# A change to a kernel

A Trainium2 kernel in raw Bass. Each change is traced through the code before it is run; then its result is given, and at the end why.

## The inputs

From the reference program:

~~~python
D_MODEL = 1024
BATCH = 1
SEQ = 512
DEPTH = 1
D_MIX = D_MODEL
D_MLSTM = D_MIX // 2
D_POOL = D_MIX - D_MLSTM
N_MLSTM_HEADS = 4
HEAD_DIM = D_MLSTM // N_MLSTM_HEADS
POOL_WINDOWS = (2, 4, 8, 16)
N_POOL_GROUPS = len(POOL_WINDOWS)
POOL_GROUP_DIM = D_POOL // N_POOL_GROUPS
N_DIRS = 2
N_GATE_COLS = N_DIRS * 2 * N_MLSTM_HEADS
D_IN_PROJ = 4 * D_MLSTM + N_GATE_COLS + D_POOL
D_FF = 4 * D_MODEL
CHUNK = 128
EPS = 1e-6
SSD_EXPAND = 2
D_INNER = SSD_EXPAND * D_MODEL
SSD_HEAD_DIM = 64
SSD_HEADS = D_INNER // SSD_HEAD_DIM
SSD_GROUPS = 4
SSD_HEADS_PER_GROUP = SSD_HEADS // SSD_GROUPS
SSD_STATE = 128
SSD_CONV = 4
SSD_CHUNK = 128
SSD_CONV_DIM = D_INNER + 2 * SSD_GROUPS * SSD_STATE
MLA_HEADS = 16
MLA_Q_LORA = 256
MLA_KV_LORA = 128
MLA_NOPE = 64
MLA_ROPE = 32
MLA_QK_DIM = MLA_NOPE + MLA_ROPE
MLA_V_DIM = 64
MLA_WIDTH = MLA_HEADS * MLA_V_DIM
ROPE_THETA = 10000.0
ATTN_Q_BLOCK = 128
D_FF_2 = 2816
FFN_CONV = 3
NORM_EPS = 1e-6
OFF_Z = D_INNER
def setup_inputs(seed=0):
    out = dict(first_inputs(seed))
    for name, value in second_inputs(seed + 1).items():
        if name != "x":
            out[name + "_2"] = value
    return out
def setup_inputs(seed=0):
    import zlib
    import numpy as np
    out = dict(_drawn_inputs(seed))
    spreads = {}
    factors = {'b_igate': 8.0,
     'g_head': 4.433,
     'norm_mix_g_2': 3.298,
     'conv_ssd_b_2': 4.123,
     'ssd_norm_g_2': 19.63,
     'q_a_norm_g_2': 8.0,
     'kv_a_norm_g_2': 8.0,
     'q_norm_g_2': 8.0,
     'k_norm_g_2': 8.0,
     'gate_b_2': 8.0,
     'norm_ffn_g_2': 11.54,
     'conv_ffn_b_2': 12.9,
     'd_skip_2': 42.096}
    for name, (base, spread) in spreads.items():
        noise = np.random.default_rng([zlib.crc32(name.encode()), seed]).standard_normal(out[name].shape)
        drawn = base * np.exp(spread * noise) if base else spread * noise
        out[name] = __import__('jax').numpy.asarray(drawn.astype(out[name].dtype))
    for name, factor in factors.items():
        out[name] = (out[name] * factor).astype(out[name].dtype)
    return out
~~~

## The kernel

This version passes the check below. Parts that the changes do not touch are left out, as marked.

~~~python
import numpy as np
import concourse.bass as bass
import concourse.mybir as mybir
P = 128
S = 512
D = 1024
KT = D // P
TOK = S // P
EPS = 1e-6
H1, DH = 4, 128
G1 = 36
WINDOWS = (2, 4, 8, 16)
# ... lines 13 to 37 left out
SLAB0, SLABS, FREED, PLACE, _freed, _freed_wide = {}, {}, {}, [], 0, 2
# ... lines 39 to 42 left out
        FREED[_name], _freed_wide = _freed_wide, _freed_wide + _n
    elif _name not in OWN_BANKS:
        FREED[_name], _freed = _freed, _freed + 2 * _n
# ... lines 46 to 48 left out
COLS, N_COLS = {}, 0
# ... lines 50 to 53 left out
    COLS[_name] = N_COLS
    N_COLS += _n
SH1, SC1, GT1, SH2, SC2, GT2 = (8 * n for n in range(6))
def build(nc, x_d, slabs_d, ada_d, cols_d, gate_w_d, pool_w_d, consts_d, inv_d, rope_d, qkg_d, out_d):
# ... lines 58 to 60 left out
    K = 1024
    def at(name, shape, dt, offset):
        return nc.alloc_sbuf_tensor_at(name, [P] + shape, dt, offset=base + offset)
# ... lines 64 to 68 left out
    h_hi, h_lo = h[:, 0:KT, :], h[:, KT:, :]
    A = 96 * K
    Z = A + 106 * K
    cols = at("cols", [N_COLS], f32, Z)
# ... lines 73 to 75 left out
    mask16_made = at("mask16_made", [2, P], bf16, A + 103 * K)
    ident16, causal16 = mask16[:, 0, :], mask16[:, 1, :]
# ... lines 78 to 84 stand in the diff
    kr_col = at("kr_col", [TOK, ROPE], f32, Z + 5312)
    sq = at("sq", [2, S], f32, A + 93 * K)
    rs = at("rs", [S], f32, A + 97 * K)
    t0 = at("t0", [S], f32, A + 99 * K)
    t1 = at("t1", [S], f32, A + 101 * K)
    UW = S + 2 * PAD
# ... lines 91 to 99 stand in the diff
    v1 = at("v1", [TOK, H1, DH + 1], f32, V1)
    u = at("u", [4, UW], f32, U)
    og = at("og", [4, S], f32, OG)
# ... lines 103 to 108 left out
    gw = at("gw", [KT, P], f32, A + 77 * K)
    gw_hi = at("gw_hi", [KT, P], f32r, A + 81 * K)
    gw_lo = at("gw_lo", [KT, P], f32r, A + 85 * K)
# ... lines 112 to 168 left out
    q_scale = at("q_scale", [2 * TOK, HU], f32, 15 * K + 512)
    stat = at("stat", [2, 3, HU], f32, 15 * K + 768)
# ... lines 171 to 176 stand in the diff
    pt = [at(f"pt_{n}", [1280], f32, (85, 90)[n] * K) for n in range(2)]
    mx = at("mx", [2, 3, TOK], f32, 95 * K + 768)
# ... lines 179 to 187 left out
    banks = [nc.alloc_psum_tensor(f"bank{n}", [P, S], f32) for n in range(8)]
    sems = {}
    def sem(name):
        if name not in sems:
            sems[name] = nc.alloc_semaphore(name)
        return sems[name]
# ... lines 194 to 202 left out
        def tell(self, ins, name, value):
            ins.then_inc(sem(name), 1)
            self.eng.wait_ge(sem(name), value)
# ... lines 206 to 222 left out
        first, wide = (P, a[:, 2 * P:]) if back else (7 * P, a[:, 0:8 * P])
# ... lines 224 to 235 left out
    first_banks, root_bank = [banks[n] for n in (4, 5)], banks[6]
# ... lines 237 to 248 left out
    block = nc.Block()
    with block:
        @block.sync
        def _(sp):
            sp.dma_start(cols[:], cols_d).then_inc(sem("cols_in"), 16)
# ... lines 254 to 263 stand in the diff
                if n == SLAB0["out"] + 1:
                    sp.wait_ge(sem("ada_used"), 3 * KT)
                    for k in range(0, KT, 4):
                        sp.dma_start(x[:, k:k + 4, :], x_d[:, k:k + 4, :]).then_inc(sem("x_in"), 16)
                if n == SLAB0["xbc"] + 1:
                    sp.wait_ge(sem("bank_free_wide"), FREED["ff2b"] + KT)
                    sp.dma_start(spill_x, x[:]).then_inc(sem("x_spilled"), 16)
                if n >= SLOTS:
                    sp.wait_ge(sem("tile_done"), 2 * (n - SLOTS) + 2)
                if n == SLAB0["mla"] + 3:
                    sp.wait_ge(sem("p3_made"), TOK * QH)
                    sp.wait_ge(sem("x_spilled"), 16)
                    for k in range(0, KT, 4):
                        sp.dma_start(x[:, k:k + 4, :], spill_x[:, k:k + 4, :]).then_inc(sem("x_back"), 16)
# ... lines 278 to 284 left out
            for m in range(KT):
                sp.wait_ge(sem("x_final"), m + 1)
                sp.dma_start(out_d[:, m, :], x[:, m, :]).then_inc(sem("out_sent"), 16)
            sp.wait_ge(sem("out_sent"), 16 * KT)
# ... lines 289 to 295 stand in the diff
                act.wait_ge(sem("tile_done"), 2 * SLAB0[name] + t + 1)
            def free(ins, name, t):
                do.tell(ins, "bank_free", FREED[name] + t + 1)
            def weight_head(n):
                act.wait_ge(sem(f"raw_in{n % SLOTS}"), 16 * (n // SLOTS) + 16)
# ... lines 301 to 332 stand in the diff
                    act.wait_ge(sem("h_scaled"), n)
                    src = (t0, t1)[k % 2]
                    if shift is None:
                        do.tell(fn(place[:, k, :], src[:], ACT.Copy), "h_head", n)
                    else:
                        do.tell(fn(place[:, k, :], src[:], ACT.Identity, bias=mod[:, shift + k:shift + k + 1]), "h_head", n)
            def unscaled_head(stage, m, place, gain_col, added):
                act.wait_ge(sem(added[0]), added[1] + m + 1)
# ... lines 341 to 377 stand in the diff
                free(fn(v1[:, 2 * m:2 * m + 2, 2 * c:2 * c + 2, 0:DH],
                        banks[m][:].rearrange("p (t h e) -> p t h e", t=2, h=2), ACT.Copy), name, m)
# ... lines 380 to 391 left out
            weight_head(4)
            query_key("q_1", 0)
# ... lines 394 to 399 stand in the diff
                act.wait_ge(sem("bc1_done"), n + 1)
# ... lines 401 to 409 left out
            for n in range(2 * H1):
# ... lines 411 to 418 left out
                        act.wait_ge(sem("ada_used"), 21)
# ... lines 420 to 428 left out
                if n == 3:
                    act.wait_ge(sem("ada_used"), 18)
# ... lines 431 to 441 left out
            for head in range(H1):
                act.wait_ge(sem("head_gated"), head + 1)
                do.tell(fn(y_hi[:, head, :], (t0, t1)[head % 2][:], ACT.Copy, scale=half_gain[:, head:head + 1]), "y_head", head + 1)
            for n in range(SLAB0["out"] + 2, SLAB0["out"] + 6):
# ... lines 446 to 452 stand in the diff
                    tile_ready(name, t)
# ... lines 454 to 456 left out
                    if t % 2:
                        weight_head(SLAB0[name] + t // 2 + 2)
                for n in range(8):
# ... lines 460 to 466 stand in the diff
            heads(3, place=h3_hi)
            root_copy(2)
            act.wait_ge(sem("bank_free"), FREED["misc"] + 2)
# ... lines 470 to 551 left out
                tile_ready("gates", t)
                if t == 0:
                    act.wait_ge(sem("bank_free"), FREED["gates"])
# ... lines 555 to 585 left out
            def unit_out(n):
                queries, c, tok = n < 8, n // 4 % 2, n % 4
                act.wait_ge(sem("heads_turned"), n + 1)
                for half in range(2):
                    h0 = 8 * c + 4 * half
                    ins = fn((q2 if queries else k2)[0:QK, h0:h0 + 4, P * tok:P * tok + P],
                             turned_banks(n)[half][0:QK, :].rearrange("p (h t) -> p h t", h=4), ACT.Copy,
                             scale=nope_gain if queries else 1.0)
# ... lines 594 to 634 left out
            for step in range(QH + 1):
                if step < QH:
# ... lines 637 to 639 left out
                    for i, lo, hi, used in spans(1):
                        act.wait_ge(sem("max_made"), TOK * hd + i + 1)
                        do.tell(fn(p3[hd % 2][:, used:used + hi], banks[i][:, 0:hi], ACT.Exp,
                                   scale=q_scale[:, TOK * (hd // HU) + i, hd % HU:hd % HU + 1],
                                   bias=mx[:, hd % 2, 1, i:i + 1], accum_out=mx[:, hd % 2, 2, i:i + 1]),
                                "p3_made", TOK * hd + i + 1)
                if step:
                    hd = step - 1
                    place = pt[hd % 2]
# ... lines 649 to 656 left out
            for n in range(8):
                weight_head(SLAB0["mla"] + n + 2)
# ... lines 659 to 665 stand in the diff
            act.wait_ge(sem("bank_free"), FREED["upa"] + 2)
            for name, pairs, down, rest in (("upa", range(16), "downa", 8), ("upb", range(16, UP_T), "downb", 2)):
                for pair in pairs:
                    if pair:
                        weight_head(SLAB0[name] + pair - pairs[0] + 2)
                        for m in range(2):
# ... lines 672 to 675 left out
                            free(fn(facc[:, m, :], up_banks[pair][m][:], ACT.Identity, scale=col("convf_w", TAPS_F * tile + TAPS_F - 1),
                                    bias=col("convf_b", tile)), name, t)
                    act.wait_ge(sem("fconv_done"), pair + 1)
                    do.tell(fn(fgate[:], facc[:, 0, :], ACT.Silu), "fgate_made", pair + 1)
                for n in range(rest):
                    weight_head(SLAB0[down] + n + 2)
# ... lines 682 to 688 stand in the diff
                dve.wait_ge(sem("w_head"), n + 1)
                part = slice(0, width(n))
                do.tell(dve.tensor_tensor(w_lo[:, n % SLOTS, part], raw[:, n % SLOTS, part], w_hi[:, n % SLOTS, part].bitcast(f32),
                                          ALU.subtract), "w_split", n + 1)
# ... lines 693 to 706 stand in the diff
                        between()
                    s = SLAB0[name] + (m if wide else m // 2)
                    dve.wait_ge(sem("tile_done"), 2 * s + (2 if wide else m % 2 + 1))
                    bank = banks[(2 if wide else 0) + m % 2]
                    if gate is None:
                        ins = dve.tensor_tensor(x[:, m, :], bank[:], x[:, m, :], ALU.add)
                    else:
                        ins = dve.scalar_tensor_tensor(x[:, m, :], bank[:], mod[:, gate + m:gate + m + 1], x[:, m, :],
                                                       ALU.mult, ALU.add)
                    free(ins, name, m, "bank_free_wide" if wide else "bank_free")
                    if total:
# ... lines 718 to 722 left out
                        else:
                            do(dve.tensor_tensor(square, x[:, m, :], x[:, m, :], ALU.mult))
                            if weighted is not None:
                                ins = dve.scalar_tensor_tensor(t0[:], square, weighted[:, m:m + 1], t0[:], ALU.mult, ALU.add)
# ... lines 727 to 730 left out
                            ins = dve.tensor_tensor(acc, acc, square, ALU.add)
# ... lines 732 to 735 left out
                    if unscaled is not None:
                        stage, place_hi, place_lo, gain_col = unscaled
                        first = KT * (stage - 3)
                        dve.wait_ge(sem("u_head"), first + m + 1)
                        do.tell(dve.scalar_tensor_tensor(place_lo[:, m, :], x[:, m, :], gain_col(m), place_hi[:, m, :].bitcast(f32),
                                                         ALU.mult, ALU.subtract), "u_ready", first + m + 1)
                    if (wide or m % 2) and not (total and m == KT - 1):
# ... lines 743 to 756 stand in the diff
                do(dve.tensor_tensor(mod[:, part].rearrange("p (i m) -> p i m", i=4), turned,
                                     cols[:, first:first + 16].rearrange("p (i m) -> p i m", i=4), ALU.add))
            def mod_gain(first, scale, name):
# ... lines 760 to 775 stand in the diff
                            "h_scaled", first + k + 1)
                scaled(0)
                for k in range(KT):
                    if k + 1 < KT:
                        scaled(k + 1)
                    dve.wait_ge(sem("h_head"), first + k + 1)
                    src, head = (t0, t1)[k % 2][:], place[0][:, k, :].bitcast(f32)
                    if shift is None:
                        ins = dve.tensor_tensor(place[1][:, k, :], src, head, ALU.subtract)
                    else:
                        ins = dve.scalar_tensor_tensor(place[1][:, k, :], src, mod[:, shift + k:shift + k + 1], head,
                                                       ALU.add, ALU.subtract)
                    do.tell(ins, "h_ready", first + k + 1)
                    if stage == 2 and k == 3:
                        weight_tail(slab + 1)
                if stage > 2:
                    weight_tail(slab + 2)
# ... lines 793 to 814 stand in the diff
            li, lf, r2, r3 = (rows[0:G1, n, :] for n in range(4))
# ... lines 816 to 844 left out
            do(dve.memset(pick1[:].bitcast(f32), 0.0))
# ... lines 846 to 852 stand in the diff
                place = p1[:, back, :]
# ... lines 854 to 861 left out
            def normalised(n):
# ... lines 863 to 872 left out
                for t in range(TOK):
                    out, num, scale = hm[:, t, head, :], halves[t // 2][:, t % 2, 0:DH], den_col[:, back, t:t + 1]
# ... lines 875 to 908 left out
            for head in range(H1):
                scale = head_scale[:, TOK * head:TOK * head + TOK].unsqueeze(2).to_broadcast([P, TOK, DH])
# ... lines 911 to 924 left out
            for head in range(H1):
                if head + 1 < H1:
                    head_gated(head + 1)
                head_tail(head)
            weight_tail(SLAB0["out"] + 1)
            mod_third(1)
            dve.wait_ge(sem("x_in"), 64)
            def last_third():
                mod_third(2)
                mod_gain(8, SC2, "g_ffn")
                do(dve.memset(pick[:].bitcast(f32), 0.0))
# ... lines 936 to 946 left out
            for half, (up, down) in enumerate((("ff1a", "ff2a"), ("ff1b", "ff2b"))):
                for t in range(16):
                    dve.wait_ge(sem("bank_free"), FREED[up] + t + 1)
# ... lines 950 to 964 left out
            dve.wait_ge(sem("bank_free"), FREED["misc"] + 4)
# ... lines 966 to 988 left out
            def dt_weighted(n):
                quad, tok = n // 4, n % 4
                dve.wait_ge(sem("xs_turned"), n + 1)
                scale = dt_col[:, tok, 8 * quad:8 * quad + 8].unsqueeze(2).to_broadcast([P, 8, SSD_P])
# ... lines 993 to 996 left out
                dve.wait_ge(sem("bank_free"), FREED["xbc"] + n + 1)
# ... lines 998 to 1179 left out
            for step in range(QH + 2):
                if step < QH:
                    hd = step
                    for half in range(2):
                        totals = mx[:, hd % 2, 2, 2 * half:2 * half + 2]
# ... lines 1185 to 1213 left out
            for up, pairs in (("upa", range(16)), ("upb", range(16, UP_T))):
                for pair in pairs:
                    place = pair - pairs[0]
                    if pair:
                        weight_tail(SLAB0[up] + place + 2)
                    for m in range(2):
                        dve.wait_ge(sem("bank_free"), FREED[up] + 2 * place + m + 1)
# ... lines 1221 to 1225 left out
                        for tap in range(TAPS_F - 1):
                            ins = dve.scalar_tensor_tensor(acc, pad[:, tap:tap + S], col("convf_w", TAPS_F * tile + tap),
# ... lines 1228 to 1237 left out
            for m in range(KT):
# ... lines 1239 to 1241 left out
                if m in (1, 3):
                    weight_tail(SLAB0["downb"] + m // 2 + 2)
# ... lines 1244 to 1250 stand in the diff
            pool.wait_ge(sem("inv_in"), 16)
            for g, size in enumerate(WINDOWS):
                pool.wait_ge(sem("bank_free"), FREED["u"] + g + 1)
# ... lines 1254 to 1265 left out
            pool.wait_ge(sem("h_scaled"), 3 * KT)
# ... lines 1267 to 1273 left out
            for hd in range(QH):
                for i, lo, hi, used in spans(1):
                    if i % 2 == 0:
                        pool.wait_ge(sem("totals_inverted"), 2 * hd + i // 2 + 1)
                    part, total = p3[hd % 2][:, used:used + hi], mx[:, hd % 2, 2, i:i + 1]
# ... lines 1279 to 1285 stand in the diff
                return pe.matmul(out, w[1], a[0], start=False, stop=stop)
            def weights(slab, tile, n=1):
                part = slice(P * tile, P * (tile + n))
                return w_hi[:, slab % SLOTS, part], w_lo[:, slab % SLOTS, part]
            def product(name, hi, lo, kt=KT, slabs=None, stage=None, between=None, made=None):
                wide = name in WIDE
                bank0, which = (2, "bank_free_wide") if wide else (0, "bank_free")
                for n in range(SLABS[name]) if slabs is None else slabs:
# ... lines 1294 to 1296 left out
                    pe.wait_ge(sem("w_split"), slab + 1)
                    if n == 0 and stage is not None:
                        if FREED[name]:
                            pe.wait_ge(sem("bank_free"), FREED[name])
                        for k in range(KT):
                            pe.wait_ge(sem("h_ready"), KT * (stage - 1) + k + 1)
# ... lines 1303 to 1308 left out
                    for m in range(1 if wide else 2):
                        t = n if wide else 2 * n + m
                        if FREED[name] + t > 1:
                            pe.wait_ge(sem(which), FREED[name] + t - 1)
                        for k in range(kt):
                            if t == 0 and made is not None:
                                pe.wait_ge(sem(made[0]), made[1] + k + 1)
# ... lines 1316 to 1328 stand in the diff
                last.then_inc(sem("total_used"), 1)
            def spread(column, name):
                for t in range(TOK):
                    last = pe.matmul(root_bank[:, P * t:P * t + P], column[:, t:t + 1].to_broadcast([P, P]), ident, start=True, stop=True)
                last.then_inc(sem(name), 1)
            def spread_root(n):
                pe.wait_ge(sem("root_inverted"), n)
                spread(rs_col, "root_spread")
            def product_from_unscaled(name, u, h, stage, totals):
                slab = SLAB0[name]
                pe.wait_ge(sem("w_split"), slab + 1)
                for k in range(KT):
                    pe.wait_ge(sem("u_ready"), KT * (stage - 3) + k + 1)
# ... lines 1342 to 1348 left out
                pe.wait_ge(sem("w_split"), slab + 2)
                pe.wait_ge(sem("bank_free"), FREED[name])
                for k in range(KT):
                    pe.wait_ge(sem("h_ready"), KT * (stage - 1) + k + 1)
# ... lines 1353 to 1359 left out
            def mod_sums(third, bank):
                pe.wait_ge(sem("ada_used"), KT * (third + 1))
                for part in range(4):
                    last = pe.matmul(bank[32 * part:32 * part + 32, :], ones[:], ada_sum[third - 1][:, S * part:S * part + S],
# ... lines 1364 to 1378 stand in the diff
                pe.wait_ge(sem("w_split"), slab + 1)
                pe.wait_ge(sem("bank_free"), FREED[name] + t - 1)
                for k in range(KT):
                    last = three(banks[m][:], weights(slab, KT * m + k), (h_hi[:, k, :], h_lo[:, k, :]), k == 0, k == KT - 1)
                last.then_inc(sem("tile_done"), 1)
# ... lines 1384 to 1390 stand in the diff
                        last = three(banks[m][:, 256 * half:256 * half + 256], (h_hi[:, k, tok], h_lo[:, k, tok]),
                                     weights(slab, 2 * k, 2), k == 0, k == KT - 1)
# ... lines 1393 to 1418 stand in the diff
            pe.wait_ge(sem("gate_rows"), 1)
# ... lines 1420 to 1430 left out
            def pass_scores(n):
# ... lines 1432 to 1434 left out
                for j, lo, hi, used in paired(back):
                    bank, first = [(b, used - b0) for b, b0, b1 in score_rows(back) if b0 <= used < b1][0]
# ... lines 1437 to 1454 left out
            pe.wait_ge(sem("bank_free"), FREED["v_0"] + 2)
# ... lines 1456 to 1468 left out
                        pe.wait_ge(sem("bank_free"), FREED["k_1"] + 2)
# ... lines 1470 to 1490 left out
                pe.wait_ge(sem("w_split"), slab + 1)
# ... lines 1492 to 1496 left out
                    pe.wait_ge(sem("bank_free"), FREED["out"])
# ... lines 1498 to 1510 left out
                    pe.wait_ge(sem("bank_free"), FREED["out"] + 2 * n + m - 1)
# ... lines 1512 to 1563 left out
                        pe.wait_ge(sem("bank_free"), FREED["xbc"] + XS_T + BC_T)
# ... lines 1565 to 1573 left out
                pe.wait_ge(sem("w_split"), slab + 1)
                if pair != 1:
                    pe.wait_ge(sem("bank_free"), FREED["z"] + pair - 1)
# ... lines 1577 to 1581 left out
                pe.wait_ge(sem("w_split"), slab + 1)
                pe.wait_ge(sem("bank_free"), FREED["gates"] + t - 1)
# ... lines 1584 to 1639 left out
                pe.wait_ge(sem("w_split"), slab + 1)
                pe.wait_ge(sem("qn_made"), 3 if queries else 1)
                if n == 0:
                    pe.wait_ge(sem("bank_free"), FREED["gates"] + 16)
# ... lines 1644 to 1675 left out
                pe.wait_ge(sem("w_split"), SSD_AT[t] + 1)
# ... lines 1677 to 1729 left out
                    pe.wait_ge(sem("w_split"), slab + 1)
# ... lines 1731 to 1752 left out
                pe.wait_ge(sem("w_split"), slab + 1)
                pe.wait_ge(sem("bank_free"), FREED["mla"] + t - 1)
# ... lines 1755 to 1766 left out
                pe.wait_ge(sem("w_split"), slab + 1)
                if t >= 6:
                    pe.wait_ge(sem("bank_free"), FREED["upa"] + t - 5)
# ... lines 1770 to 1775 left out
            pe.wait_ge(sem("w_split"), down + 1)
# ... lines 1777 to 1780 left out
                        pe.wait_ge(sem("bank_free"), FREED["downb"] + m - 1)
# ... lines 1782 to 1849 left out
    cols = np.concatenate([by_name[name] for name in COLS], axis=1)
    ada = one["w_ada"].reshape(KT, P, 3, 2048).transpose(2, 0, 1, 3).reshape(3 * KT, P, 2048)
    x_t = f["x"][0].T.reshape(KT, P, S).transpose(1, 0, 2)
    at = np.arange(P)
# ... lines 1854 to 1872 left out
~~~

## The check

Each version is built for the chip and then run in the instruction-level simulator with its race detector on. The run must end, and the outputs must be finite and agree with the reference within bounds. A version can fail by a data race, a semaphore race, a deadlock, NaN or inf, wrong values, a read of memory that it has not written, or a refusal by the build. The simulator fills memory that was never written with NaN and refuses most reads of bytes that still belong to an earlier tile. The race detector takes semaphore waits and drains, with what follows from them, as order. Queue order serves between TensorE's matmuls and transposes, except in the row-tile case below; on another engine it does not order a compute instruction's write after an earlier compute instruction's read, whatever the distance. It also counts as data races, when nothing orders them, two engines on one PSUM bank and 32-partition quadrant, reads included; two matmuls from different row tiles of one tiling mode into one bank and quadrant; and two Pool instructions in which different Q7 cores both read or both write the same 16 partitions, the cores being counted from each operand's start partition. A wait on an engine's compute instruction covers its earlier compute instructions. Most reads of SBUF or PSUM bytes last written under another tensor's name are refused, padding included.

## Change 1, to the kernel above

~~~diff
--- before.py
+++ after.py
@@ -78,7 +78,7 @@
     mod = at("mod", [48], f32, Z + 3968)
     gain = at("gain", [16], f32, Z + 4160)
     small = at("small", [16], f32, Z + 4224)
-    eps, c_act = small[:, 0:1], small[:, 8:16]
+    eps, c_act, one_of_32 = small[:, 0:1], small[:, 8:16], small[:, 6:7]
     mean = at("mean", [P], f32, Z + 4288)
     ones = at("ones", [32], f32, Z + 4800)
     pick = at("pick", [32], f32r, Z + 4928)
@@ -91,9 +91,12 @@
     V1, U, OG, HM, P1 = (A + 16 * K, A + 16 * K + 8256, A + 24640 + 8448, A + 33088 + 8 * K, A + 33088 + 16 * K)
     SUM1, SUM2, TAIL = P1 + 10 * K, P1 + 18 * K, P1 + 26 * K
     X0, X1, INV = 0, 8 * K, A + 77 * K
-    ADA_AT = [A + n * 8 * K for n in range(7)] + [SUM2] + [OG, HM] + [X0, X1, OG, INV] * 2 + [X0, X1, OG, X0, X1, X0]
-    ADA_USER = {8: 5, 9: 6, 12: 8, 14: 10, 15: 11, 16: 12, 17: 13, 18: 14, 19: 15, 20: 16, 21: 18, 22: 19, 23: 21}
-    ada_chunk = [at(f"ada_chunk_{n}", [2048], f32, place) for n, place in enumerate(ADA_AT)]
+    ADA_AT = [None] * KT + [OG, HM] + [X0, X1, OG, INV] * 2 + [X0, X1, OG, X0, X1, X0]
+    ADA_USER = {8: 5, 9: 7, 12: 8, 14: 10, 15: 11, 16: 12, 17: 13, 18: 14, 19: 15, 20: 16, 21: 18, 22: 19, 23: 21}
+    ada_chunk = [at(f"ada_chunk_{n}", [2048], f32, place) if n >= KT else None for n, place in enumerate(ADA_AT)]
+    ada_pair = [at(f"ada_pair_{n}", [KT, 2, 2 * P], f32, A + 16 * K * n) for n in range(4)]
+    tile_rows = at("tile_rows", [2, 2 * P], f32, A + 93 * K)
+    first_sq = at("first_sq", [KT, S], f32, 80 * K)
     ada_sum = [at(f"ada_sum_{n}", [2048], f32, place) for n, place in enumerate((SUM1, SUM2))]
     mod_row = at("mod_row", [S], f32, TAIL)
     qk = at("qk", [8, S], f32, A)
@@ -171,6 +174,7 @@
     k_sum = small[:, 4:8]
     nope_gain = gain[0:QK, 0:1]
     eps_squared = small[:, 4:5]
+    first_root = kr_col[:, 0, 0:TOK]
     rs_x_col, rs_col = small[:, 8:8 + TOK], small[:, 12:12 + TOK]
     spill_x = nc.dram_tensor("spill_x", (P, KT, S), f32, kind="Internal").ap()
     p3 = [at(f"p3_{n}", [1280], f32, place) for n, place in enumerate((80 * K, A + 48 * K))]
@@ -254,10 +258,20 @@
             for k in range(0, KT, 4):
                 sp.dma_start(x[:, k:k + 4, :], x_d[:, k:k + 4, :]).then_inc(sem("x_in"), 16)
             sp.dma_start(consts[:], consts_d).then_inc(sem("consts_in"), 16)
-            sp.dma_start(gw[:], gate_w_d).then_inc(sem("gate_w_in"), 16)
+            by_tile = ada_d[0:KT].rearrange("n p (s c) -> p n s c", s=2)
+            def ada_tiles(first, last, name):
+                place = ada_pair[first // 2][:, :, :, P * (first % 2):P * (first % 2) + P * (last - first)]
+                for part in range(2):
+                    sp.dma_start(place[:, :, part, :], by_tile[:, :, part, P * first:P * last]).then_inc(sem(name), 16)
+            ada_tiles(0, 1, "ada_in0")
             for n in range(N_SLABS):
                 if n == 1:
-                    sp.wait_ge(sem("ada_in6"), 16)
+                    ada_tiles(1, 2, "ada_in1")
+                    sp.dma_start(gw[:], gate_w_d).then_inc(sem("gate_w_in"), 16)
+                    ada_tiles(2, 4, "ada_in2")
+                if n == 2:
+                    ada_tiles(4, 6, "ada_in3")
+                    ada_tiles(6, 8, "ada_in4")
                 if n == 3:
                     sp.wait_ge(sem("gates_done"), 1)
                     sp.dma_start(pool_w[:], pool_w_d).then_inc(sem("pool_w_in"), 16)
@@ -289,7 +303,7 @@
         @block.scalar
         def _(act):
             do = Steps(act, "act_step")
-            n_sq, n_root = 0, 0
+            n_root = 1
             def fn(out, in_, f, **kw):
                 return act.activation(out, in_, f, **kw)
             def tile_ready(name, t):
@@ -301,32 +315,15 @@
                 if n >= SLOTS:
                     act.wait_ge(sem("tile_done"), 2 * (n - SLOTS) + 2)
                 do.tell(fn(w_hi[:, n % SLOTS, 0:width(n)], raw[:, n % SLOTS, 0:width(n)], ACT.Copy), "w_head", n + 1)
-            def squares(tiles, buf):
-                nonlocal n_sq
-                for tile in tiles:
-                    if n_sq >= 2:
-                        act.wait_ge(sem("sq_used"), n_sq - 1)
-                    n_sq += 1
-                    do.tell(fn(buf[:, (n_sq - 1) % 2, :], tile, ACT.Square), "sq_ready", n_sq)
-            def root(buf, totals=None, floor=eps):
+            def root(totals, floor=eps):
                 nonlocal n_root
-                if totals is None:
-                    act.wait_ge(sem("sq_used"), n_sq)
-                else:
-                    act.wait_ge(sem("total_used"), totals)
-                if n_root:
-                    act.wait_ge(sem("root_used"), n_root)
+                act.wait_ge(sem("total_used"), totals)
+                act.wait_ge(sem("root_used"), n_root)
                 n_root += 1
-                if totals is None:
-                    do.tell(fn(buf[:], banks[7][:], ACT.Sqrt, bias=floor), "root_ready", n_root)
-                else:
-                    do.tell(fn(rs_col, banks[7][:, 0:TOK], ACT.Sqrt, bias=floor), "root_ready", n_root)
+                do.tell(fn(rs_col, banks[7][:, 0:TOK], ACT.Sqrt, bias=floor), "root_ready", n_root)
             def root_copy(n):
                 act.wait_ge(sem("root_spread"), n)
                 do.tell(fn(rs[:], root_bank[:], ACT.Copy), "root_copied", n - 1)
-            def norm():
-                squares([x[:, k, :] for k in range(KT)], sq)
-                root(rs)
             def heads(stage, shift=None, place=h_hi):
                 for k in range(KT):
                     n = KT * (stage - 1) + k + 1
@@ -341,37 +338,49 @@
                 do.tell(fn(place[:, m, :], x[:, m, :], ACT.Copy, scale=gain_col), "u_head", KT * (stage - 3) + m + 1)
             def ada_load(n):
                 act.dma_start(ada_chunk[n][:], ada_d[n, :, :]).then_inc(sem(f"ada_in{n % 12}"), 16)
-            for n in range(KT):
-                ada_load(n)
             act.wait_ge(sem("cols_in"), 16)
             act.wait_ge(sem("set"), 1)
             do.tell(fn(c_act, cols[:, COLS["c"]:COLS["c"] + KT], ACT.Silu), "c_ready", 1)
-            act.wait_ge(sem("x_in"), 32)
-            norm()
+            for k in range(KT):
+                act.wait_ge(sem("x_in"), 16 if k < 4 else 32)
+                do.tell(fn(first_sq[:, k, :], x[:, k, :], ACT.Square), "first_squared", k + 1)
+            def tile_copy(j):
+                act.wait_ge(sem("ada_rows"), j + 1)
+                do.tell(fn(tile_rows[:, j % 2, :], banks[(4, 7)[j % 2]][:, 0:2 * P], ACT.Copy), "ada_copied", j + 1)
+            def first_head(k):
+                act.wait_ge(sem("h_scaled"), k + 1)
+                do.tell(fn(h_hi[:, k, :], (t0, t1)[k % 2][:], ACT.Identity, bias=mod[:, SH1 + k:SH1 + k + 1]), "h_head", k + 1)
+            tile_copy(0)
+            act.wait_ge(sem("first_summed"), 1)
+            do.tell(fn(first_root, banks[5][:, 0:TOK], ACT.Sqrt, bias=eps), "root_ready", 1)
             weight_head(0)
+            tile_copy(1)
+            for j in range(0, KT, 2):
+                if j:
+                    tile_copy(j)
+                    tile_copy(j + 1)
+                first_head(j)
+                first_head(j + 1)
+                if j == 2:
+                    weight_head(1)
             def mod_copy(third, bank):
-                act.wait_ge(sem("mod_rows"), third) if third else act.wait_ge(sem("ada_used"), KT)
-                do.tell(fn(mod_row[:], bank[:], ACT.Copy), "mod_row", third + 1)
+                act.wait_ge(sem("mod_rows"), third)
+                do.tell(fn(mod_row[:], bank[:], ACT.Copy), "mod_row", third)
             def ada_refill(first, last):
                 for n in range(first, last):
                     if n in ADA_USER:
                         act.wait_ge(sem("ada_used"), ADA_USER[n] + 1)
                     ada_load(n)
-            mod_copy(0, banks[4])
-            ada_refill(KT, KT + 2)
-            heads(1, SH1)
-            ada_refill(KT + 2, KT + 4)
-            for n in range(1, 3):
-                weight_head(n)
+            ada_refill(KT, KT + 4)
+            weight_head(2)
             act.wait_ge(sem("gates_done"), 1)
             do(fn(rows[0:G1, 0, :], banks[5][0:G1, :], ACT.Identity, bias=col("gate_bias", 0, 0, G1)))
             do.tell(fn(rows[0:G1, 1, :], banks[5][64:64 + G1, :], ACT.Identity, bias=col("gate_bias", 0, 64, G1)),
                     "gates_biased", 1)
-            ada_refill(KT + 4, KT + 6)
             def query_key(name, t):
                 first = 4 * (name[0] == "k") + 2 * int(name[2])
                 tile_ready(name, t)
-                free(fn(qk[:, first + t, :], banks[t][:], ACT.Copy, scale=1.0 if first >= 4 else DH ** -0.5), name, t)
+                free(fn(qk[:, first + t, :], banks[2 + t if name == "k_0" else t][:], ACT.Copy, scale=1.0 if first >= 4 else DH ** -0.5), name, t)
             def value(name, m):
                 c = int(name[2])
                 tile_ready(name, m)
@@ -394,6 +403,7 @@
             act.wait_ge(sem("a_turned"), 1)
             do(fn(a_col[:], banks[6][:, 0:TOK * G1].rearrange("p (t g) -> p t g", t=TOK), ACT.Copy))
             do.tell(fn(floor_col[:], banks[7][:, 0:TOK * G1].rearrange("p (t g) -> p t g", t=TOK), ACT.Exp), "cols_made", 1)
+            ada_refill(KT + 4, KT + 6)
             def exponentials1(n):
                 head, back = n // 2, n % 2
                 r = 32 * back + head
@@ -446,7 +456,7 @@
                 weight_head(n)
                 if n == SLAB0["out"] + 3:
                     mod_copy(2, banks[5])
-            root(rs, totals=1)
+            root(1)
             heads(2, SH2)
             for half, name in enumerate(("ff1a", "ff1b")):
                 for t in range(16):
@@ -460,7 +470,7 @@
                     weight_head(SLAB0[name.replace("1", "2")] + n + 2)
                     if name == "ff1b":
                         unscaled_head(3, n, h_hi, gain[:, n:n + 1], ("bank_free_wide", FREED["ff2b"]))
-            root(rs, totals=2, floor=eps_squared)
+            root(2, floor=eps_squared)
             act.wait_ge(sem("total_used"), 3)
             do.tell(fn(rs_x_col, banks[2][:, 0:TOK], ACT.Sqrt, bias=eps), "x_root", 1)
             weight_head(SLAB0["xbc"])
@@ -659,7 +669,7 @@
                 if n >= 4:
                     for m in (2 * n - 8, 2 * n - 7):
                         unscaled_head(4, m, u4_hi, col("g_ffn2", m), ("bank_free", FREED["wo"]))
-            root(rs, totals=4)
+            root(4)
             weight_head(SLAB0["upa"] + 2)
             heads(4)
             root_copy(3)
@@ -682,7 +692,7 @@
         @block.vector
         def _(dve):
             do = Steps(dve, "dve_step")
-            n_root = 0
+            n_root = 1
             def free(ins, name, t, which="bank_free"):
                 do.tell(ins, which, FREED[name] + t + 1)
             def weight_tail(n):
@@ -693,14 +703,11 @@
             def split(hi, lo, src):
                 do(dve.tensor_copy(hi, src))
                 return dve.tensor_tensor(lo, src, hi.bitcast(f32), ALU.subtract)
-            def inverse_root(buf):
+            def inverse_root():
                 nonlocal n_root
                 n_root += 1
                 dve.wait_ge(sem("root_ready"), n_root)
-                if n_root == 1:
-                    do(dve.reciprocal(buf[:], buf[:]))
-                else:
-                    do.tell(dve.reciprocal(rs_col, rs_col), "root_inverted", n_root - 1)
+                do.tell(dve.reciprocal(rs_col, rs_col), "root_inverted", n_root - 1)
             def add_to_x(name, gate=None, wide=False, total=0, between=None, weighted=None, unscaled=None):
                 for m in range(KT):
                     if between is not None and m == 7:
@@ -743,14 +750,14 @@
                         weight_tail(s + 2)
             def add_chunk(n):
                 acc = ada_sum[n // KT - 1][:]
-                dve.wait_ge(sem(f"ada_in{n % 12}"), 16 * (n // 12) + 16)
+                dve.wait_ge(sem(f"ada_in{n % 12}"), 48 if 12 <= n < 17 else 32 if n >= 20 else 16)
                 if n % KT == 0:
                     ins = dve.tensor_scalar(acc, ada_chunk[n][:], c_act[:, 0:1], None, ALU.mult)
                 else:
                     ins = dve.scalar_tensor_tensor(acc, ada_chunk[n][:], c_act[:, n % KT:n % KT + 1], acc, ALU.mult, ALU.add)
                 do.tell(ins, "ada_used", n + 1)
             def mod_third(third):
-                dve.wait_ge(sem("mod_done"), third + 1)
+                dve.wait_ge(sem("mod_done"), third)
                 part = slice(16 * third, 16 * third + 16)
                 first = COLS["b_ada"] + 16 * third
                 turned = banks[5 if third == 2 else 4][:].rearrange("p (m i r) -> p i m r", m=4, i=4)[:, :, :, 0]
@@ -760,16 +767,14 @@
                 do(dve.scalar_tensor_tensor(gain[:, first:first + KT], mod[:, scale:scale + KT], 1.0,
                                             cols[:, COLS[name]:COLS[name] + KT], ALU.add, ALU.mult))
             def modulated(stage, scale, shift=None, place=(h_hi, h_lo), slab=None):
-                spread = rs
-                if stage > 1:
-                    inverse_root(rs)
-                    if stage == 3:
-                        dve.wait_ge(sem("x_root"), 1)
-                        do(dve.reciprocal(rs_x_col, rs_x_col))
-                    if stage > 2:
-                        weight_tail(slab + 1)
-                    dve.wait_ge(sem("root_spread"), n_root - 1)
-                    spread = root_bank
+                inverse_root()
+                if stage == 3:
+                    dve.wait_ge(sem("x_root"), 1)
+                    do(dve.reciprocal(rs_x_col, rs_x_col))
+                if stage > 2:
+                    weight_tail(slab + 1)
+                dve.wait_ge(sem("root_spread"), n_root - 1)
+                spread = root_bank
                 first = KT * (stage - 1)
                 def scaled(k):
                     do.tell(dve.scalar_tensor_tensor((t0, t1)[k % 2][:], x[:, k, :], scale(k), spread[:], ALU.mult, ALU.mult),
@@ -793,22 +798,58 @@
                 do.tell(dve.tensor_copy(small[:, 2:3], small[:, 0:1]), "root_used", n_root)
             do(dve.memset(small[:], EPS))
             do(dve.memset(eps_squared, EPS * EPS))
+            do(dve.memset(one_of_32, 1.0 / 32))
             do(dve.memset(ones[:], 1.0))
             do.tell(dve.memset(mean[:], 1.0 / D), "set", 1)
             for n in range(2):
                 do.tell(dve.memset(small[:, 3:4], 0.0), "bank_free_wide", n + 1)
-            dve.wait_ge(sem("gate_w_in"), 16)
-            do.tell(split(gw_hi[:], gw_lo[:], gw[:]), "gate_w_split", 1)
-            inverse_root(rs)
+            dve.wait_ge(sem("first_squared"), 2)
+            do(dve.tensor_tensor(rs[:], first_sq[:, 0, :], first_sq[:, 1, :], ALU.add))
+            for k in range(2, KT):
+                dve.wait_ge(sem("first_squared"), k + 1)
+                ins = dve.tensor_tensor(rs[:], rs[:], first_sq[:, k, :], ALU.add)
+                if k < KT - 1:
+                    do(ins)
+                else:
+                    do.tell(ins, "first_total", 1)
+            def modulation(j):
+                dve.wait_ge(sem("ada_used"), j + 1)
+                by_part = [a.rearrange("p (s k) -> p s k", s=2)[:, :, at_k:at_k + 1]
+                           for a, at_k in ((mod[:, 0:16], j), (banks[(4, 7)[j % 2]][:, 2 * P:2 * P + 2], 0),
+                                           (cols[:, COLS["b_ada"]:COLS["b_ada"] + 16], j))]
+                do(dve.tensor_tensor(by_part[0], by_part[1], by_part[2], ALU.add))
+                do.tell(dve.scalar_tensor_tensor(gain[:, j:j + 1], mod[:, SC1 + j:SC1 + j + 1], 1.0,
+                                                 cols[:, COLS["g_mix"] + j:COLS["g_mix"] + j + 1], ALU.add, ALU.mult),
+                        "tile_modulated", j + 1)
+            def first_scaled(k):
+                do.tell(dve.scalar_tensor_tensor((t0, t1)[k % 2][:], x[:, k, :], gain[:, k:k + 1], root_bank[:], ALU.mult, ALU.mult),
+                        "h_scaled", k + 1)
+            def first_tail(k):
+                dve.wait_ge(sem("h_head"), k + 1)
+                do.tell(dve.scalar_tensor_tensor(h_lo[:, k, :], (t0, t1)[k % 2][:], mod[:, SH1 + k:SH1 + k + 1],
+                                                 h_hi[:, k, :].bitcast(f32), ALU.add, ALU.subtract), "h_ready", k + 1)
+            modulation(0)
+            dve.wait_ge(sem("root_ready"), 1)
+            do.tell(dve.reciprocal(first_root, first_root), "first_inverted", 1)
             weight_tail(0)
-            mod_third(0)
-            mod_gain(0, SC1, "g_mix")
-            modulated(1, lambda k: gain[:, k:k + 1], SH1)
+            modulation(1)
+            dve.wait_ge(sem("first_spread"), 1)
+            for j in range(0, KT, 2):
+                if j:
+                    modulation(j)
+                    modulation(j + 1)
+                first_scaled(j)
+                first_scaled(j + 1)
+                first_tail(j)
+                first_tail(j + 1)
+                if j == 0:
+                    dve.wait_ge(sem("gate_w_in"), 16)
+                    do.tell(split(gw_hi[:], gw_lo[:], gw[:]), "gate_w_split", 1)
+                if j == 2:
+                    weight_tail(1)
+            do.tell(dve.tensor_copy(small[:, 2:3], small[:, 0:1]), "root_used", 1)
             do(dve.memset(row_parts[:].bitcast(f32), 0.0))
-            for n in range(1, 3):
-                weight_tail(n)
-            for n in range(KT, KT + 2):
-                add_chunk(n)
+            weight_tail(2)
             do.tell(dve.memset(v1[:, :, :, DH:DH + 1], 1.0), "v1_ones", 1)
             do(dve.tensor_scalar(half_gain[:], cols[:, COLS["g_head"]:COLS["g_head"] + H1], 0.5, None, ALU.mult))
             dve.wait_ge(sem("gates_biased"), 1)
@@ -846,7 +887,7 @@
             do(dve.tensor_copy(pick1[0:G1, :], ident[0:G1, 0:G1]))
             do.tell(dve.tensor_copy(pick1[64:64 + G1, :], ident[64:64 + G1, 64:64 + G1]), "gate_rows", 1)
             weight_tail(4)
-            for n in range(KT + 2, KT + 4):
+            for n in range(KT, KT + 4):
                 add_chunk(n)
             def weighted(n):
                 head, back = n // 2, n % 2
@@ -1244,7 +1285,7 @@
         @block.gpsimd
         def _(pool):
             do = Steps(pool, "pool_step")
-            pool.wait_ge(sem("ada_used"), 5)
+            pool.wait_ge(sem("ada_used"), 6)
             do.tell(pool.memset(u[:], 0.0), "u_zeroed", 1)
             pool.wait_ge(sem("h_scaled"), KT)
             do(pool.memset(win[:], 0.0))
@@ -1279,7 +1320,6 @@
                     pool.tensor_scalar(part, part, total, 1.0, ALU.mult, ALU.mult).then_inc(sem("p3_scaled"), 1)
         @block.tensor
         def _(pe):
-            n_sq = 0
             def three(out, w, a, start, stop):
                 pe.matmul(out, w[0], a[0], start=start, stop=False)
                 pe.matmul(out, w[0], a[1], start=False, stop=False)
@@ -1316,13 +1356,6 @@
                             last = three(banks[bank0 + t % 2][:], weights(slab, (16 if wide else KT) * m + k),
                                          (hi[:, k, :], lo[:, k, :]), k == 0, k == kt - 1)
                         last.then_inc(sem("tile_done"), 2 if wide else 1)
-            def sum_squares(n, buf, bank=banks[7]):
-                nonlocal n_sq
-                for k in range(n):
-                    pe.wait_ge(sem("sq_ready"), n_sq + 1)
-                    pe.matmul(bank[:], mean[:], buf[:, n_sq % 2, :], start=k == 0, stop=k == n - 1)\
-                      .then_inc(sem("sq_used"), 1)
-                    n_sq += 1
             def column_totals(squares, bank=banks[7]):
                 for t in range(TOK):
                     last = pe.matmul(bank[:, t:t + 1], squares[:, P * t:P * t + P], mean[:, 0:1], start=True, stop=True)
@@ -1364,15 +1397,24 @@
                                      start=True, stop=True)
                 last.then_inc(sem("mod_rows"), 1)
             def mod_turn(third, bank):
-                pe.wait_ge(sem("mod_row"), third + 1)
+                pe.wait_ge(sem("mod_row"), third)
                 for m in range(4):
                     last = pe.transpose(bank[:, P * m:P * m + P], mod_row[:, P * m:P * m + P], ident)
                 last.then_inc(sem("mod_done"), 1)
-            def mod_chunk(n):
-                pe.wait_ge(sem(f"ada_in{n}"), 16)
-                for part in range(4):
-                    last = pe.matmul(banks[4][32 * part:32 * part + 32, :], c_act[:, n:n + 1].to_broadcast([P, 32]),
-                                     ada_chunk[n][:, S * part:S * part + S], start=n == 0, stop=n == KT - 1)
+            def rows_of_tile(j):
+                pe.wait_ge(sem(f"ada_in{j if j < 2 else j // 2 + 1}"), 32)
+                if j >= 2:
+                    pe.wait_ge(sem("tile_modulated"), j - 1)
+                for n in range(KT):
+                    place = banks[(4, 7)[j % 2]][32 * (n % 4):32 * (n % 4) + 32, 0:2 * P].rearrange("p (s c) -> p s c", s=2)
+                    last = pe.matmul(place, c_act[:, n:n + 1].to_broadcast([P, 32]),
+                                     ada_pair[j // 2][:, n, :, P * (j % 2):P * (j % 2) + P], start=n < 4, stop=n >= 4)
+                last.then_inc(sem("ada_rows"), 1)
+            def turn_rows(j):
+                pe.wait_ge(sem("ada_copied"), j + 1)
+                for part in range(2):
+                    last = pe.matmul(banks[(4, 7)[j % 2]][:, 2 * P + part:2 * P + part + 1], tile_rows[:, j % 2, P * part:P * part + P],
+                                     one_of_32, start=True, stop=True)
                 last.then_inc(sem("ada_used"), 1)
             def tile(name, t):
                 slab, m = SLAB0[name] + t // 2, t % 2
@@ -1384,7 +1426,7 @@
             def value_tile(name, m):
                 slab = SLAB0[name]
                 pe.wait_ge(sem("w_split"), slab + 1)
-                pe.wait_ge(sem("bank_free"), FREED[name] + m - 1)
+                pe.wait_ge(sem("bank_free"), FREED["q_0"] + m + 1 if name == "v_0" else FREED[name] + m - 1)
                 for half in range(2):
                     tok = slice(P * (2 * m + half), P * (2 * m + half + 1))
                     for k in range(KT):
@@ -1393,26 +1435,48 @@
                 last.then_inc(sem("tile_done"), 1)
             pe.wait_ge(sem("set"), 1)
             pe.wait_ge(sem("c_ready"), 1)
-            for n in range(2):
-                mod_chunk(n)
-            sum_squares(KT, sq)
-            for n in range(2, KT):
-                mod_chunk(n)
+            rows_of_tile(0)
+            turn_rows(0)
+            pe.wait_ge(sem("first_total"), 1)
+            for t in range(TOK):
+                last = pe.matmul(banks[5][:, t:t + 1], rs[:, P * t:P * t + P], mean[:, 0:1], start=True, stop=True)
+            last.then_inc(sem("first_summed"), 1)
+            rows_of_tile(1)
+            turn_rows(1)
             pe.wait_ge(sem("consts_in"), 16)
-            mod_turn(0, banks[4])
-            pe.wait_ge(sem("gate_w_split"), 1)
-            pe.wait_ge(sem("w_split"), 1)
-            for k in range(KT):
+            pe.wait_ge(sem("first_inverted"), 1)
+            spread(first_root, "first_spread")
+            def gates_step(k):
+                last = three(banks[5][:], (gw_hi[:, k, :], gw_lo[:, k, :]), (h_hi[:, k, :], h_lo[:, k, :]), k == 0, k == KT - 1)
+                if k == KT - 1:
+                    last.then_inc(sem("gates_done"), 1)
+            def first_step(slab, k):
+                if k == 0:
+                    pe.wait_ge(sem("w_split"), slab + 1)
                 pe.wait_ge(sem("h_ready"), k + 1)
-                gates = three(banks[5][:], (gw_hi[:, k, :], gw_lo[:, k, :]), (h_hi[:, k, :], h_lo[:, k, :]), k == 0, k == KT - 1)
-                if k == KT - 1:
-                    gates.then_inc(sem("gates_done"), 1)
                 for m in range(2):
-                    last = three(banks[m][:], weights(0, KT * m + k), (h_hi[:, k, :], h_lo[:, k, :]), k == 0, k == KT - 1)
+                    last = three(banks[2 * slab + m][:], weights(slab, KT * m + k), (h_hi[:, k, :], h_lo[:, k, :]), k == 0, k == KT - 1)
                     if k == KT - 1:
                         last.then_inc(sem("tile_done"), 1)
-            for t in range(2):
-                tile("k_0", t)
+            first_step(0, 0)
+            first_step(0, 1)
+            for j in (2, 4, 6):
+                rows_of_tile(j)
+                if j == 2:
+                    pe.wait_ge(sem("gate_w_split"), 1)
+                gates_step(j - 2)
+                turn_rows(j)
+                rows_of_tile(j + 1)
+                gates_step(j - 1)
+                turn_rows(j + 1)
+                for k in {2: (), 4: (0, 1, 2, 3), 6: (4, 5)}[j]:
+                    first_step(1, k)
+                first_step(0, j)
+                first_step(0, j + 1)
+            gates_step(6)
+            gates_step(7)
+            first_step(1, 6)
+            first_step(1, 7)
             for m in range(2):
                 value_tile("v_0", m)
             tile("q_1", 0)
~~~

### Trace

1. Hunks in order.
   - `one_of_32` is `small[:, 6:7]`.
   - The first eight `ada_chunk`s become four `ada_pair`s of 16 KiB at A..A+64K. `tile_rows` is at A+93K, `first_sq` at 80K..96K, and `first_root` inside `kr_col`.
   - SP loads the pairs on `ada_in0..4` and moves `gw`.
   - ACT drops `squares`/`norm` and gains `first_sq`, `tile_copy`, `first_head`. `k_0` is copied from banks 2 and 3. `ada_refill` calls move.
   - The wait for the first four `x` tiles becomes 16.
   - DVE sums squares in `rs` and runs `modulation`, `first_scaled`, `first_tail`. `add_chunk` counts change, and `root` counters start at 1.
   - Pool waits for `ada_used` 6. PE gains `rows_of_tile`, `turn_rows`, `first_step`, `gates_step`.

2. Pair memory. `[KT, 2, 2*P]` f32 is 8·2·256·4 = 16384 bytes, so pair 2 is A+32768..A+49152 and pair 3 is A+49152..A+65536.
   - Chunk 8 (OG, A+33088..A+41280) lies in pair 2, tiles 4 and 5. Its wait is `ada_used` 6, sent by `turn_rows(5)`.
   - Chunk 9 (A+41280..A+49472) enters pair 3 too and waits for 8.
   - `u` spans A+24640..A+33088, pairs 1 and 2, and Pool waits for 6.
   - `v1` is in pair 1, and its memset follows `modulation(7)`, which waited for 8.
   - Chunks 10 and 11 overwrite `x`. ACT issues them after `first_head(7)`, which waited for `h_scaled` 8, the last read of `x`.
   All are ordered.

3. Semaphore values of the weight chunks.
   - `ada_tiles` issues two DMAs, each +16, and PE waits for 32, the full sum. Tiles 2 and 3 use index 2, tiles 4 and 5 use 3, tiles 6 and 7 use 4, as `j // 2 + 1` gives.
   - Chunks 12..16 return to `ada_in0..4`: 32 + 16 = 48, as written.
   - Chunks 17..19 use fresh names (16); 20..23 are second uses (32).
   The arithmetic agrees.

4. Modulation arithmetic. Quadrant n%4 accumulates chunks n and n+4 (`start=n < 4`). Start clears bits only in its own quadrant. `turn_rows` contracts 128 partitions with 1/32, and each partial row stands on 32 partitions, so the sum is exact. The columns written are 256 and 257. `one_of_32` is written by DVE before `set`, for which PE waits.

5. Banks 4 and 7. Can PE overwrite bank 4 for tile 2 while DVE reads tile 0? `tile_modulated` must reach `j - 1` = 1, told by `modulation(0)`. For j=7 it must reach 6, told by `modulation(5)`, the last user of bank 7. ACT reads between `ada_rows` and `ada_copied`, and `turn_rows` waits for the latter. `tile_rows[j % 2]` is rewritten only after `ada_rows` j+1, which covers the earlier `turn_rows(j-2)`.

6. Bank 5 holds totals, then gates. ACT reads it before `root_ready` 1, DVE inverts and tells `first_inverted`, and PE waits for that before `gates_step(0)`. Bank 6 gets the spread, and DVE waits for `first_spread`.

7. Hand run for deadlock.
   - PE: tiles 0 and 1, spread, `first_step(0, 0..1)` needing `w_split` 1 and `h_ready` 1, 2.
   - DVE gives `weight_tail(0)`, `modulation(1)`, scaled 0 and 1, tails 0 and 1, then `gate_w_split`.
   - ACT gives heads 0 and 1 before `tile_copy(2)`.
   - j=2: rows 2, gates 0, turn 2, rows 3, gates 1, turn 3. DVE then reaches tails 2 and 3 and `weight_tail(1)`, with ACT's `weight_head(1)` before it.
   - j=4: `first_step(1, 0)` needs `w_split` 2, already reachable.
   - j=6 and the tail follow alike.
   `gates_step` has no `h_ready` wait, but each k follows a `first_step(0, k)` that has one. `tile_done` goes 1, 2 for slab 0 and 3, 4 for slab 1. No cycle shows.

8. Banks 0 to 3. `value_tile("v_0", m)` reuses bank m after `FREED["q_0"] + m + 1`. `tile("q_1", 0)` waits for `FREED["q_1"] - 1`, which also covers both `k_0` copies out of banks 2 and 3.

9. Root counters. `root(1)` waits for `root_used` 1, told after the new loop, and produces `root_ready` 2. `inverse_root` also goes 1 to 2 and tells `root_inverted` 1. `mod_rows`, `mod_row` and `mod_done` now start at 1 on both sides. `add_chunk(8)` raises `ada_used` to 9 before ACT's chunk 12 needs it.

10. `first_sq` at 80K: the layout of `raw`, `w_hi`, `w_lo` and `h` is left out. An owner written by ACT's `weight_head(0)` or DVE's tails would be safe, because those come after the sum. Whether left-out lines put another tensor on `kr_col`'s bytes is also not shown. No verdict rests on either.

11. The wait on `x`. SP runs `for k in range(0, KT, 4): sp.dma_start(x[:, k:k + 4, :], ...).then_inc(sem("x_in"), 16)`: two DMAs, back to back, one semaphore, no wait between. ACT now runs `act.wait_ge(sem("x_in"), 16 if k < 4 else 32)`, where the removed line waited for 32. Can 16 be met by increments of the second DMA? According to the Trainium skill's page "DMA: Bandwidth & Descriptors", each SDMA engine posts its own +1, the 16 engines finish independently, and completion is not FIFO per issuing engine. Two in-flight DMAs sharing one semaphore can therefore meet the count early. For example, 12 increments from the first and 4 from the second give 16 while part of `x[:, 0:4, :]` has not landed.

12. Does another line order this read? Before it ACT waits for `cols_in` 16 and `set` 1. The first concerns another DMA, the second a DVE memset. `c_ready` is ACT's own. Nothing delays the second `x` DMA until the first completes, and the single queue gives no completion order. The suspicion stands: the wait for 16 can be met by different increments. The old 32 was the complete sum and had no such ambiguity, and the new pair loads correctly wait for their complete 32.

13. Weighing. The new bank and buffer handovers, the values and the queue orders close. The open fault is the intermediate wait on `x_in`, at the first square, ahead of every other new step. It exists in the program structure on every schedule, and its consequence would be a read of `x` that is possibly too early. The forecast is a semaphore race on `x_in`. The remaining uncertainty is whether the detector treats two DMAs of one queue as completing in order.

Verdict before the run: it fails with a semaphore race (chance of passing: 27 in 100).

### Result

The version failed with a semaphore race.

~~~text
SemaphoreRace: Activation (I-495) waits for semaphore $101 x_in >= 16, which can be met by SP (I-191) (incremented it to 16) and also by SP (I-192) (incremented it to 32): on hardware the wait may pass after either.
~~~

## Trying a fix

Step 11 found this fault: I-191 and I-192 are SP's two `x` loads, and I-495 is ACT's wait for `x_in` 16. The first half needs its own semaphore; the early start then stays, and DVE's later wait for 64 must drop to 48.

~~~diff
--- before.py
+++ after.py
@@ -257,5 +257,5 @@
             sp.dma_start(cols[:], cols_d).then_inc(sem("cols_in"), 16)
             for k in range(0, KT, 4):
-                sp.dma_start(x[:, k:k + 4, :], x_d[:, k:k + 4, :]).then_inc(sem("x_in"), 16)
+                sp.dma_start(x[:, k:k + 4, :], x_d[:, k:k + 4, :]).then_inc(sem("x_in" if k else "x_first"), 16)
             sp.dma_start(consts[:], consts_d).then_inc(sem("consts_in"), 16)
             by_tile = ada_d[0:KT].rearrange("n p (s c) -> p n s c", s=2)
@@ -343,5 +343,5 @@
             do.tell(fn(c_act, cols[:, COLS["c"]:COLS["c"] + KT], ACT.Silu), "c_ready", 1)
             for k in range(KT):
-                act.wait_ge(sem("x_in"), 16 if k < 4 else 32)
+                act.wait_ge(sem("x_first" if k < 4 else "x_in"), 16)
                 do.tell(fn(first_sq[:, k, :], x[:, k, :], ACT.Square), "first_squared", k + 1)
             def tile_copy(j):
@@ -970,5 +970,5 @@
             weight_tail(SLAB0["out"] + 1)
             mod_third(1)
-            dve.wait_ge(sem("x_in"), 64)
+            dve.wait_ge(sem("x_in"), 48)
             def last_third():
                 mod_third(2)
~~~

Each first-half square now waits for the only DMA on `x_first`. The second half brings `x_in` to 16, and the two reloads, held until `ada_used` 24, bring it to 48, all of which DVE counts. The risks are a left-out wait on `x_in` with an old count, one more semaphore in the pool, and a second fault behind this early one. The printed handovers close, so a pass is likely. Chance of passing: 85 in 100.

The patched version passed the check.

The pass confirms that the two counters and DVE's count of 48 agree with every wait on `x_in`, left-out lines included (the patched version was not run on a chip). The patch cures the fault: each wait for 16 is now the full count of one DMA. It gives up nothing of the change, since the first four squares still start without the second load, and adds one semaphore.

## Why change 1 failed

The deciding rule is on the Trainium skill's page "DMA: Bandwidth & Descriptors": a copy's increments come from engines that finish independently, so with two copies in flight together on one semaphore a partial count names no copy. Where a wait counts a copy's increments, an increment outside the count is safe only when ordered after the wait or after the counted increments; the second copy's are ordered after neither. The removed code waited for the full 32 before its first square. By the same page a chip could square stale `x` bytes and give wrong values (not run).

The trace in hindsight. The forecast of the verdict was right, and step 11 decided it. Step 13 has false words: it puts the fault "at the first square, ahead of every other new step", but `do(dve.memset(one_of_32, 1.0 / 32))` is new and comes before `set`, for which ACT waits before that square. The first result settles step 13's doubt: the detector does not take two copies of one queue as completing in order. The patched version keeps the code of steps 2 to 9, so their closures stand under the check. Its pass also settles, under the check, step 10, which rested on left-out lines about `first_sq` and `kr_col`.

To carry over. When a wait counts only some of the DMAs on one semaphore, as after a full sum is lowered to start work earlier, check that each increment left out of the count is ordered after the wait or after the counted increments. Where one is ordered after neither, the count identifies no particular DMA.
